# A change to a kernel

A Trainium2 kernel in raw Bass. Each change is traced through the code before it is run; then its result is given, and at the end why.

## The inputs

From the reference program:

~~~python
D_MODEL = 1024
BATCH = 1
SEQ = 1024
DEPTH = 1
HEAD_DIM = 64
N_ATT_HEADS = 6
N_KV_GROUPS = 2
ATT_WIDTH = N_ATT_HEADS * HEAD_DIM
KV_WIDTH = N_KV_GROUPS * HEAD_DIM
N_IDX_HEADS = 8
IDX_DIM = 32
TOPK_MAX = 256
Q_BLOCK = 128
CONV_CHANNELS = 384
SHORT_CONV_K = 3
N_CROSS_HEADS = 4
CROSS_WIDTH = N_CROSS_HEADS * HEAD_DIM
MEM_LEN = 256
N_BRANCHES = 3
D_FF = 2816
FFN_CONV_K = 3
ROPE_THETA = 500000.0
ROPE_FRACTION = 4
NORM_EPS = 1e-6
PROJ_SIZES = (ATT_WIDTH, KV_WIDTH, KV_WIDTH, N_IDX_HEADS * IDX_DIM, IDX_DIM, N_IDX_HEADS,
              3 * CONV_CHANNELS, CROSS_WIDTH, N_BRANCHES * D_MODEL)
PROJ_WIDTH = sum(PROJ_SIZES)
N_MIXERS = 2
N_MEM = 256
MEM_HEADS = 4
MEM_HD = 64
SB_HEADS = 12
SB_HD = 64
SB_BLOCK = 128
HG_HEADS = 6
HG_DK = 128
HG_DV = 128
HG_CHUNK = 64
D_FF_2 = 4 * D_MODEL
D_MIX = SB_HEADS * SB_HD + MEM_HEADS * MEM_HD
SB_PROJ = 3 * SB_HEADS * SB_HD + MEM_HEADS * MEM_HD
N_LAYERS_A = (DEPTH + N_MIXERS - 1) // N_MIXERS
LN_EPS = 1e-5
def setup_inputs(seed=0):
    out = dict(first_inputs(seed))
    for name, value in second_inputs(seed + 1).items():
        if name != "x":
            out[name + "_2"] = value
    return out
def setup_inputs(seed=0):
    import zlib
    import numpy as np
    out = dict(_drawn_inputs(seed))
    spreads = {}
    factors = {'b_gate': 8.0, 'g_mem': 8.0, 'g_ffn': 4.074, 'g_final': 2.702, 'ln_ffn_b_2': 2.782}
    for name, (base, spread) in spreads.items():
        noise = np.random.default_rng([zlib.crc32(name.encode()), seed]).standard_normal(out[name].shape)
        drawn = base * np.exp(spread * noise) if base else spread * noise
        out[name] = __import__('jax').numpy.asarray(drawn.astype(out[name].dtype))
    for name, factor in factors.items():
        out[name] = (out[name] * factor).astype(out[name].dtype)
    return out
~~~

## The kernel

This version passes the check below. Parts that the changes do not touch are left out, as marked.

~~~python
from contextlib import ExitStack
import numpy as np
import concourse.bass as bass
from concourse import mybir
F32 = mybir.dt.float32
F32R = mybir.dt.float32r
ACT = mybir.ActivationFunctionType
ALU = mybir.AluOpType
AX = mybir.AxisListType
P = 128
S = 1024
D = 1024
KB = D // P
TB = S // P
MEM = 256
HD = 64
ATT_H, GROUPS = 6, 2
IDX_H, IDX_D = 8, 32
TOPK = 256
# ... lines 20 to 26 left out
SCALE = HD ** -0.5
IDX_SCALE = (IDX_H * IDX_D) ** -0.5
NEG = -1e30
TAKEN = -3e38
# ... lines 31 to 37 left out
T_MEM = 8
T_CONV = 14
T_GATE = 23
# ... lines 41 to 78 left out
def logits_at(s, j):
    first, last = DSA_X0[s - 2] - 1, DSA_X0[s - 1] - 2
# ... lines 81 to 90 left out
    step, half, rows = (HD, HD // 8, P) if t >= T_K else (IDX_D, IDX_D // 8, IDX_D if t == T_KI else P)
# ... lines 92 to 120 left out
def cols(h):
    return slice(0, S) if h is None else slice(512 * h, 512 * h + 512)
def place(norm, k, h):
    ps = pieces(norm)
    return ps.index((k, h)) if (k, h) in ps else ps.index((k, None))
def squares_before(norm, k=0, h=None):
    return sum(len(pieces(n)) for n in range(1, norm)) + (place(norm, k, h) if k else 0)
def added_before(norm, k=0, h=None):
    return (sum(1 <= p[0] < KB - 1 for n in range(1, norm) for p in pieces(n))
            + (sum(1 <= p[0] < KB - 1 for p in pieces(norm)[:place(norm, k, h)]) if k else 0))
def summed_before(norm, k=0, h=None):
# ... lines 132 to 137 stand in the diff
    body(0)
    with eng.Fori(1, n) as i:
        body(i)
def build(nc, io, out):
    with ExitStack() as ctx:
        base = (nc.sbuf_base + 31) // 32 * 32
        def at(name, shape, dtype, kib):
            return nc.alloc_sbuf_tensor_at(name, shape, dtype, offset=base + int(kib * 1024))
        def sem(name):
            return ctx.enter_context(nc.semaphore(name))
# ... lines 148 to 152 left out
        a_hi = at("a_hi", [P, KB, S], F32R, 24)
        a_lo = at("a_lo", [P, KB, S], F32R, 56)
        T = at("T", [P, 4, S], F32, 88)
        mats = {name: at(name, [P, P], F32, kib) for name, kib in MATRICES.items()}
        ident, ones = mats["ident"], mats["ones"]
# ... lines 158 to 161 left out
        Y0 = 112
        k_f = at("k_f", [P, S], F32, Y0)
        q_f = at("q_f", [P, 3, S], F32, Y0 + 4)
        v_f = at("v_f", [P, TB, P], F32, Y0 + 16)
        score = at("score", [P, score_at(TB)], F32, Y0 + 20)
        rope_tab = at("rope_tab", [P, 4, S], F32, Y0 + 20)
        x_in = at("x_in", [P, KB, S], F32, Y0 + 38)
        qi_f = at("qi_f", [P, 2, S], F32, Y0 + 38)
        ki_f = at("ki_f", [P, S], F32, Y0 + 46)
        qc_f = at("qc_f", [P, 2, S], F32, Y0 + 98)
        x_squares = at("x_squares", [P, KB, 512], F32, Y0 + 74)
# ... lines 173 to 184 stand in the diff
        yc_hi = at("yc_hi", [P, 3, S], F32R, Y0 + 74)
        yc_lo = at("yc_lo", [P, 3, S], F32R, Y0 + 86)
        gates = at("gates", [P, 4, S], F32, Y0 + 38)
        ya_f = at("ya_f", [P, 3, S], F32, Y0 + 38)
        ya_hi = at("ya_hi", [P, 3, S], F32R, Y0 + 58)
        ya_lo = at("ya_lo", [P, 3, S], F32R, Y0 + 70)
        back = at("back", [P, 4, S], F32, Y0 + 82)
        kk_hi = [at(f"kk_hi{g}", [P, S], F32R, Y0 + (98, 102)[g]) for g in range(GROUPS)]
        kk_lo = [at(f"kk_lo{g}", [P, S], F32R, Y0 + (106, 54)[g]) for g in range(GROUPS)]
# ... lines 194 to 210 left out
        def par(name, k=0):
            return small[:, SMALL[name] + k:SMALL[name] + k + 1]
        own_sum, own_total, own_square = tiny[:, 232:240], tiny[:, 240:248], tiny[:, 248:256]
        row_max, neg_max = tiny[:, 0:8], tiny[:, 8:16]
        row_least = neg_max
        row_sum, inv_sum = tiny[:, 16:24], tiny[:, 24:32]
        std, rstd = tiny[:, 32:40], tiny[:, 40:48]
        best = tiny[:, 48:96].rearrange("p (b e) -> p b e", e=8)
        taps_act, taps_dve = tiny[:, 96:96 + 6 * FG], tiny[:, 128:128 + 6 * FG]
        wi_f = tiny[:, 160:160 + TB * IDX_H].rearrange("p (i h) -> p i h", h=IDX_H)
        dense = ctx.enter_context(nc.psum_tensor("dense", [P, 2, S], F32))
        side = ctx.enter_context(nc.psum_tensor("side", [P, 2, S], F32))
        weights_loaded = [sem(f"weights_loaded{r}") for r in range(RAW)]
        weights_rounded, weights_split = sem("weights_rounded"), sem("weights_split")
        tile_done, first_done = sem("tile_done"), sem("first_of_two_done")
        sums_free = pair("sums_free")
# ... lines 227 to 239 left out
        parts = {n: (sem(n + "_rounded"), sem(n + "_split")) for n in (
            "h", "mem", "ym", "yc", "ya", "merged", "h2", "hidden", "x2", "mem2", "y2", "x3", "hidden2")}
        yc_ready = sem("conv_out_ready")
# ... lines 243 to 248 left out
        mturned = sem("mem_values_turned")
        lg_ready, lg_max, lg_exp, lg_p = sem("logits_ready"), sem("row_max_ready"), sem("exp_ready"), sem("probs_ready")
        lg_t, lg_tc, lg_o, lg_oc = (sem("probs_turned"), sem("probs_copied"), sem("heads_ready"), sem("heads_copied"))
# ... lines 252 to 257 left out
        conv_used = sem("conv_gate_used")
# ... lines 259 to 301 left out
        def emptied(eng, u, i=0, per=0):
            eng.wait_ge(sums_free[u % 2], i * (per // 2) + (u // 2 + 1))
# ... lines 304 to 312 left out
        def meet(eng, me, count):
            count[0] += 1
            eng.drain().then_inc(met[me], 1)
            for other in met:
                if other != me:
                    eng.wait_ge(met[other], count[0])
# ... lines 319 to 414 left out
        def _(pe):
            met_n = [0]
            def halves(psum, s, width=S):
                return [psum[:, s, c:min(c + 512, width)] for c in range(0, width, 512)]
            def product(slot, outs, hi, lo, blocks, at_block=0, ready=None, begin=0, end=True, order=range(KB)):
                for b in range(begin, blocks):
                    k = order[b]
                    w = slice(P * (at_block + k), P * (at_block + k) + P)
                    stop = end and b == blocks - 1
                    if ready is not None:
                        pe.wait_ge(ready, b + 1)
                    for c, o in enumerate(outs):
                        x = slice(c * 512, c * 512 + o.shape[-1])
                        pe.matmul(o, w_hi[:, slot, w], hi[:, k, x], start=b == 0, stop=False)
                        pe.matmul(o, w_hi[:, slot, w], lo[:, k, x], start=False, stop=False)
                    for c, o in enumerate(outs):
                        x = slice(c * 512, c * 512 + o.shape[-1])
                        last = pe.matmul(o, w_lo[:, slot, w], hi[:, k, x], start=False, stop=stop)
                return last
            def tile(t, u, hi=a_hi, lo=a_lo, blocks=KB, width=S, at_block=0, ready=None, i=0, per=(0, 0),
                     done=tile_done):
                s = u % 2
                if u >= 2:
                    pe.wait_ge(sums_free[s], i * (per[1] // 2) + u // 2)
                pe.wait_ge(weights_split, i * per[0] + (t + 1))
                product(t % 2, halves(dense, s, width), hi, lo, blocks, at_block, ready).then_inc(done, 1)
# ... lines 441 to 463 left out
            def first_two(t, u, ready, sums=None, spread=None, sums_at=2, spread_at=6, lag=4):
                for n in range(KB + lag):
# ... lines 466 to 469 left out
                    for m in range(2):
# ... lines 471 to 473 left out
                        if b == 0:
                            if u + m >= 2:
                                pe.wait_ge(sums_free[(u + m) % 2], (u + m) // 2)
                            pe.wait_ge(weights_split, t + m + 1)
# ... lines 478 to 480 left out
                for m in range(2):
# ... lines 482 to 485 left out
                    last.then_inc(tile_done, 1)
# ... lines 487 to 509 left out
            def last_two(norm, t, u, sums):
                for m in range(2):
                    pe.wait_ge(sums_free[(u + m) % 2], (u + m) // 2)
                    pe.wait_ge(weights_split, t + m + 1)
                    half_product(t + m, half_bank(norm, KB - 2 + m, 0), a_hi, a_lo, 0, 0, KB, KB).then_inc(half_tile, 1)
# ... lines 515 to 517 left out
                half_product(t, o, a_hi, a_lo, 1, 3, KB, KB).then_inc(tile_done, 1)
                spread(norm, 0)
                half_product(t + 1, half_bank(norm, KB - 1, 1), a_hi, a_lo, 1, 0, KB, KB).then_inc(tile_done, 1)
# ... lines 521 to 525 left out
            def memory_spread():
                pe.wait_ge(mem_diag, 1)
                pe.matmul(side[:, 1, 0:MEM], ones[:, :], T[:, 2, 0:MEM], start=True, stop=True).then_inc(mem_spread, 1)
# ... lines 529 to 531 left out
            for t in range(T_KI, T_MEM):
# ... lines 533 to 537 left out
                if t == 2:
                    pe.wait_ge(sums_free[0], 1)
                    pe.wait_ge(weights_split, t + 1)
                    product(0, halves(dense, 0), a_hi, a_lo, KB // 2, end=False)
                    memory_spread()
                    product(0, halves(dense, 0), a_hi, a_lo, KB, begin=KB // 2).then_inc(tile_done, 1)
                    pe.wait_ge(mem_scaled, KB)
                    emptied(pe, T_KI)
                    for b in range(TB):
                        last = pe.matmul(side[:, 0, b * IDX_H:b * IDX_H + IDX_H], T[:, 0, b * P:b * P + P],
                                         small[:, SMALL["pick_wi"]:SMALL["pick_wi"] + IDX_H], start=True, stop=True,
                                         skip_group_check=True)
                    last.then_inc(wi_turned, 1)
            def memory_block(t, b):
                if b == 0:
                    pe.wait_ge(sums_free[t % 2], t // 2)
                    pe.wait_ge(weights_split, t + 1)
# ... lines 555 to 557 left out
                if b == KB - 1:
                    last.then_inc(tile_done, 1)
# ... lines 560 to 563 left out
            for b in range(TB):
                last = pe.transpose(side[:, 1, b * P:b * P + P], T[:, T_V % 2, b * P:b * P + P], ident[:, :])
            last.then_inc(att_v_turned, 1)
            pe.wait_ge(idx_split, 1 + IDX_H)
            for n in range(IDX_STEPS):
                i, h = TOPK // P + n // IDX_H, n % IDX_H
                q = slice(i * P - TOPK, i * P - TOPK + P)
                if n >= 2:
                    pe.wait_ge(rel_ready, n - 1)
                if n == 1:
                    pe.wait_ge(att_v_taken, 1)
                for c in range(0, P * (i + 1), 512):
                    e = min(P * (i + 1), c + 512)
                    last = pe.matmul(side[:, n % 2, c:e], qi_stack[0:STACK, h, q], ki_stack[0:STACK, c:e], start=True, stop=True)
                last.then_inc(idx_ready, 1)
                m = n + BEFORE_INDEX
                if m < IDX_STEPS:
                    memory_block(T_MEM + m // KB, m % KB)
            pe.wait_ge(rel_ready, IDX_STEPS)
# ... lines 583 to 589 stand in the diff
            def memory(u_kv, qc, n0):
                emptied(pe, u_kv + 2)
                emptied(pe, u_kv + 3)
                for mt in range(2):
                    for j in range(2):
                        last = pe.transpose(side[:, 0, mt * MEM + j * P:mt * MEM + j * P + P],
                                            vm_t[:, j, mt * P:mt * P + P], ident[:, :])
                last.then_inc(mturned, 1)
                meet(pe, "pe", met_n)
                for n in range(TB + 2):
                    if n < TB:
                        if n >= 2:
                            pe.wait_ge(lg_exp, n0 + n - 1)
                        for h in range(4):
                            o = 512 * (h % 2) + MEM * (h // 2)
                            r = slice(HD * (h % 2), HD * (h % 2) + HD)
                            last = pe.matmul(side[:, n % 2, o:o + MEM], qc[r, h // 2, n * P:n * P + P], km_f[r, h // 2, :],
                                             start=h < 2, stop=True, skip_group_check=True)
                        last.then_inc(lg_ready, 1)
                    if 1 <= n <= TB:
                        probs_turn(n - 1, n0, KB)
                    if n >= 2:
                        b = n - 2
                        pe.wait_ge(lg_tc, n0 + b + 1)
                        for h in range(4):
                            q = 2 * (h % 2) + h // 2
                            for mt in range(2):
                                last = pe.matmul(dense[:, b % 2, h * P:h * P + P], vm_f[:, mt, h // 2 * P:h // 2 * P + P],
                                                 T[:, 2 + b % 2, (2 * q + mt) * P:(2 * q + mt) * P + P],
# ... lines 619 to 627 stand in the diff
                        t = T_GATE + 4 * j + c
                        if c < 3:
                            tile(t, t, i=i, per=(8, 8))
# ... lines 631 to 637 stand in the diff
                            product(t % 2, halves(side, j), ym_hi, ym_lo, 2, at_block=3).then_inc(tile_done, 1)
            repeat(pe, 4, gate_blocks)
            pe.wait_ge(k_low, GROUPS)
            for s in range(2):
                pe.wait_ge(branch_free[s], 4)
                emptied(pe, T_ATT - 2 + s)
            def att_logits(n):
                s, j = n // REP, n % REP
                i, g = DSA_PLAN[s]
                pe.wait_ge(q_low, s + 1)
                if n >= 2:
                    pe.wait_ge(d_least, n - 1)
                for c in range(0, P * (i + 1), 512):
                    e = min(P * (i + 1), c + 512)
                    pe.matmul(side[:, n % 2, c:e], qq[:, s % DSA_QUERIES, j, :], kk_hi[g][:, c:e], start=True, stop=False)
                    last = pe.matmul(side[:, n % 2, c:e], qq[:, s % DSA_QUERIES, j, :], kk_lo[g][:, c:e], start=False, stop=True)
# ... lines 654 to 680 left out
            pe.wait_ge(weights_split, T_ATT + 1)
            pe.wait_ge(parts["ya"][1], TB // 2)
            half_product(T_ATT, dense[:, T_ATT % 2, cols(0)], ya_hi, ya_lo, 0, 0, 3, 3)
            pe.wait_ge(d_taken, DSA_STEPS)
            pe.wait_ge(parts["ya"][1], TB)
            half_product(T_ATT, dense[:, T_ATT % 2, cols(1)], ya_hi, ya_lo, 1, 0, 3, 3).then_inc(first_done, 1)
            for n in range(KB // 2):
# ... lines 688 to 692 left out
                product(t % 2, halves(side, n % 2), ya_hi, ya_lo, 3, at_block=3).then_inc(tile_done, 1)
# ... lines 694 to 699 left out
            def feed(t0, u0, ups, hidden, blocks, per, begin, n0, halve=False):
                def group(i):
# ... lines 702 to 708 left out
                    pe.wait_ge(weights_split, i * per[0] + (t + 1))
                    for m in range(2):
                        u = u0 + ups + m
                        pe.wait_ge(sums_free[u % 2], i * (per[1] // 2) + u // 2)
                        if m == 0:
                            pe.wait_ge(hidden, i * blocks + (n0 + blocks - 1))
                        product(t % 2, halves(dense, u % 2), b_hi, b_lo, blocks - 1, m * blocks, end=False)
                    pe.wait_ge(hidden, i * blocks + (n0 + blocks))
                    for m in range(2):
                        product(t % 2, halves(dense, (u0 + ups + m) % 2), b_hi, b_lo, blocks, m * blocks, begin=blocks - 1
                                ).then_inc(tile_done if m else first_done, 1)
# ... lines 720 to 740 left out
            def project(p, c, half, begin, end):
                t = T_SB + 3 * p + c
                if begin == 0:
                    if half == 0:
                        pe.wait_ge(weights_split, t + 1)
# ... lines 746 to 789 left out
            def values(u):
                head, kind, b = u // HEAD_STEPS, u % HEAD_STEPS // 4, 3 - u % 4
                c0, kb = P * b if kind < 2 else 0, b + 4 * (kind == 1)
                first = u % 4 == 0 and kind < 2
# ... lines 794 to 800 left out
                pe.matmul(o, sv[:, head % 3, kb, :], wt_lo[:, u % 2, c0:512], start=False, stop=group_end(u) is not None,
                          skip_group_check=True).then_inc(pv_done, 1)
# ... lines 803 to 857 left out
        def _(act):
            met_n = [0]
# ... lines 860 to 874 left out
            def high(norm, k, h, src, which):
                act.wait_ge(scaled, KB * (2 * norm + h) + k + 1)
                act.activation(a_hi[:, k, cols(h)], src[:, cols(h)], ACT.Copy).then_inc(parts[which][0], 1)
            def shift(norm, k, h, bias, which):
                act.wait_ge(scaled, KB * (2 * norm + h) + k + 1)
                act.activation(x_res[:, k, cols(h)], third(k)[:, cols(h)], ACT.Identity, bias=par(bias, k)).then_inc(shifted, 1)
                act.drain()
                if which is None:
                    act.dma_start(out[:, k, cols(h)], x_res[:, k, cols(h)]).then_inc(out_stored, 16)
                else:
                    act.activation(a_hi[:, k, cols(h)], x_res[:, k, cols(h)], ACT.Copy).then_inc(parts[which][0], 1)
# ... lines 886 to 907 left out
            def swap_rows(t):
                act.drain()
# ... lines 910 to 922 left out
            for t in range(T_KI, T_MEM):
                act.wait_ge(tile_done, t + 1)
                if t >= 2:
                    act.wait_ge(roped, t - 1)
                act.activation(T[:, t % 2, :], dense[:, t % 2, :], ACT.Copy).then_inc(sums_free[t % 2], 1)
                if t < T_V and t != 1:
                    swap_rows(t)
                if t == 1:
                    act.wait_ge(mem_own, 1)
                    act.activation(std[:, 0:2], own_sum[:, 0:2], ACT.Sqrt, bias=EPS_RMS, scale=1.0 / D).then_inc(mem_std, 1)
                    for k in range(KB):
                        act.wait_ge(mem_scaled, k + 1)
                        act.activation(m_hi[:, k, :], m_in[:, k, :], ACT.Copy).then_inc(parts["mem"][0], 1)
# ... lines 936 to 938 left out
            def memory_copy(t, u, n, qc):
                act.wait_ge(tile_done, t + 1)
                dst, width = (km_f[:, n, :], MEM) if n < 2 else (vm_t[:, n - 2, :], MEM) if n < 4 else (qc[:, n - 4, :], S)
                act.activation(dst, dense[:, u % 2, 0:width], ACT.Copy).then_inc(sums_free[u % 2], 1)
            for n in range(IDX_STEPS):
# ... lines 944 to 951 left out
                act.activation(T[:, n % 2, 0:P * (i + 1)], side[:, n % 2, 0:P * (i + 1)], ACT.Relu).then_inc(rel_ready, 1)
# ... lines 953 to 955 left out
            def memory(yf, y0, n0):
                meet(act, "act", met_n)
                for n in range(TB + 2):
                    if n < TB:
                        act.wait_ge(lg_max, n0 + n + 1)
                        if n >= 2:
                            act.wait_ge(lg_t, n0 + n - 1)
                        for q in range(4):
                            e = 4 * (n % 2) + q
                            last = act.activation(T[:, n % 2, q * MEM:q * MEM + MEM], side[:, n % 2, q * MEM:q * MEM + MEM],
                                                  ACT.Exp, bias=neg_max[:, e:e + 1], scale=SCALE,
                                                  accum_out=row_sum[:, e:e + 1])
                        last.then_inc(lg_exp, 1)
                    if 1 <= n <= TB:
                        copy_turned(n - 1, n0, S)
                    if n >= 2:
                        b = n - 2
                        act.wait_ge(lg_o, n0 + b + 1)
                        heads = dense[:, b % 2, 0:512].rearrange("p (j e q) -> p j e q", j=2, e=2)
                        for e in range(2):
                            r = slice(HD * e, HD * e + HD)
                            last = act.activation(yf[r, y0:y0 + 2, b * P:b * P + P], heads[r, :, e, :], ACT.Copy)
                        last.then_inc(lg_oc, 1)
            def copy_turned(n, n0, width):
                act.wait_ge(lg_t, n0 + n + 1)
# ... lines 981 to 991 stand in the diff
                    act.wait_ge(d_ready, REP * (s - DSA_QUERIES + 1))
                act.activation(qq[group_rows(g), s % DSA_QUERIES, :, :], q_f[group_rows(g), :, i * P:i * P + P], ACT.Copy,
                               scale=-SCALE).then_inc(q_high, 1)
            for g in range(GROUPS):
# ... lines 996 to 1009 stand in the diff
            def gate_blocks(i):
                first = isinstance(i, int)
                for j in range(2):
                    t = T_GATE + 4 * j
                    for c in range(3):
                        b = SMALL["b_gate"] + 3 * j + c
                        act.activation(bias_now[:, :], small[:, b:b + 1] if first else small[:, bass.ds(i * 6 + b, 1)], ACT.Copy)
                        act.drain()
                        act.wait_ge(tile_done, i * 8 + (t + c + 1))
                        dst = T[:, j, :] if c == 0 else gates[:, 2 * j + c - 1, :]
                        if not first and c == 0:
                            act.wait_ge(gate_spilled[j], i * 16)
                        if not first and c == 1:
                            act.wait_ge(part_spilled[j], i * 16)
                        act.activation(dst, dense[:, (t + c) % 2, :], ACT.Sigmoid, bias=bias_now[:, :]
                                       ).then_inc(sums_free[(t + c) % 2], 1)
                        act.drain()
                        if c == 0:
                            act.dma_start(spill_gate[bass.ds(i * 2 + j, 1)].rearrange("a p s -> p (a s)")
                                          if not first else spill_gate[j], T[:, j, :]).then_inc(gate_spilled[j], 16)
                    act.wait_ge(part_ready, i * 2 + (j + 1))
                    act.dma_start(spill_part[bass.ds(i * 2 + j, 1)].rearrange("a p s -> p (a s)")
                                  if not first else spill_part[j], gates[:, 2 * j, :]).then_inc(part_spilled[j], 16)
# ... lines 1033 to 1037 left out
            def exponentials(n):
                e = n % 8
                act.wait_ge(d_least, n + 1)
                act.activation(strip_of(n), strip_of(n), ACT.Exp, bias=row_least[:, e:e + 1], scale=-1.0,
                               accum_out=row_sum[:, e:e + 1]).then_inc(d_exp, 1)
# ... lines 1043 to 1047 left out
            for x in range(len(DSA_TURNS) + DSA_LAG + 1):
                if x < len(DSA_TURNS):
# ... lines 1050 to 1052 left out
                    act.activation(pt[:, x % 4, :], att_turn_bank(x), ACT.Copy).then_inc(d_copied, 1)
# ... lines 1054 to 1072 left out
            for j in range(KB):
# ... lines 1074 to 1076 left out
                act.activation(a_hi[:, j, :], T[:, j % 2, :], ACT.Copy).then_inc(parts["merged"][0], 1)
# ... lines 1078 to 1081 left out
            act.activation(m_hi[:, :, :], m_in[:, :, :], ACT.Copy).then_inc(parts["mem2"][0], 1)
# ... lines 1083 to 1099 left out
            def gated(i, t0, n_f, f0, per):
                cols = SMALL["taps_ff"] + 6 * f0
                act.drain()
                act.activation(taps_act[:, 0:6 * n_f], small[:, bass.ds(i * (6 * FG) + cols, 6 * n_f)]
                               if not isinstance(i, int) else small[:, cols:cols + 6 * n_f], ACT.Copy)
                act.drain()
                for f in range(n_f):
                    for c in range(2):
                        t = t0 + 2 * f + c
                        u = gu[0] + 2 * f + c
                        act.wait_ge(tile_done, i * per + (t + 1))
# ... lines 1111 to 1113 left out
                        act.activation(T[:, slot, :], dense[:, u % 2, :], ACT.Copy,
                                       scale=taps_act[:, 6 * f + 3 * c + 2:6 * f + 3 * c + 3]).then_inc(tap_ready, 1)
# ... lines 1116 to 1155 left out
            def take_q(p, half):
# ... lines 1157 to 1161 left out
                for e in range(2):
                    if 2 * p + e >= 3:
                        act.wait_ge(z_ready, HEAD_STEPS * (2 * p + e - 2))
                    for d in range(2):
                        last = act.activation(qs_hi[HD * d:HD * d + HD, (2 * p + e) % 3, x], src[HD * e:HD * e + HD, :], ACT.Copy,
                                              scale=SCALE)
# ... lines 1168 to 1275 left out
        def _(dve):
            met_n = [0]
# ... lines 1278 to 1337 left out
            def low(dst, k, src, which, n):
                dve.wait_ge(parts[which][0], n)
                dve.tensor_tensor(dst[1], src, dst[0].bitcast(F32), ALU.subtract).then_inc(parts[which][1], 1)
# ... lines 1341 to 1368 left out
            dve.drain()
# ... lines 1370 to 1380 left out
            def rotate(t, dst, rows=P):
# ... lines 1382 to 1385 left out
                dve.drain()
                return dve.tensor_tensor(dst, dst, T[r, other, :], ALU.add)
            def stack_low(t):
                if t == T_KI:
                    dve.wait_ge(idx_round, 1)
                    dve.tensor_tensor(ki_stack[2 * IDX_D:STACK, :], ki_f[0:IDX_D, :], ki_stack[0:IDX_D, :].bitcast(F32),
                                      ALU.subtract).then_inc(idx_split, 1)
                    return
                for h in range(4):
                    n = 4 * (t - T_QI) + h
                    dve.wait_ge(idx_round, n + 2)
                    dve.tensor_tensor(qi_stack[IDX_D:2 * IDX_D, n, :], qi_f[IDX_D * h:IDX_D * h + IDX_D, t - T_QI, TOPK:S],
                                      qi_stack[0:IDX_D, n, :].bitcast(F32), ALU.subtract).then_inc(idx_split, 1)
# ... lines 1399 to 1401 left out
            dve.drain().then_inc(roped, 1)
# ... lines 1403 to 1408 left out
            dve.tensor_copy(v_f[:, :, :], side[:, 1, :].rearrange("p (b d) -> p b d", d=P)).then_inc(att_v_taken, 1)
            dve.memset(score[:, 0:score_at(2)], 0.0)
            for n in range(IDX_STEPS):
                i, h = TOPK // P + n // IDX_H, n % IDX_H
                w = P * (i + 1)
                sc = score[:, score_at(i):score_at(i) + w]
                dve.wait_ge(rel_ready, n + 1)
                if h == 0:
                    dve.tensor_scalar(sc, T[:, n % 2, 0:w], wi_f[:, i, h:h + 1], None, ALU.mult).then_inc(rel_used, 1)
                else:
                    dve.drain()
                    dve.scalar_tensor_tensor(sc, T[:, n % 2, 0:w], wi_f[:, i, h:h + 1], sc, ALU.mult, ALU.add
                                             ).then_inc(rel_used, 1)
            dve.drain()
# ... lines 1423 to 1426 left out
            dve.drain()
            def topk_round():
                for i in range(TOPK // P, TB):
                    dve.max(best[:, i - TOPK // P, :], score[:, score_at(i):score_at(i + 1)])
                dve.drain()
                for i in range(TOPK // P, TB):
                    sc = score[:, score_at(i):score_at(i + 1)]
                    dve.match_replace(sc, best[:, i - TOPK // P, :], sc, TAKEN)
                dve.drain()
            def memory(n0, layer):
                dve.wait_ge(mturned, layer + 1)
                dve.tensor_copy(vm_f[:, :, :], side[:, 0, 0:512].rearrange("p (m d) -> p m d", m=2))
                meet(dve, "dve", met_n)
                for n in range(TB):
                    e = 4 * (n % 2)
                    dve.wait_ge(lg_ready, n0 + n + 1)
                    dve.tensor_reduce(row_max[:, e:e + 4], side[:, n % 2, :].rearrange("p (q m) -> p q m", q=4), AX.X,
                                      ALU.max)
                    dve.drain()
                    dve.tensor_scalar(neg_max[:, e:e + 4], row_max[:, e:e + 4], -SCALE, None, ALU.mult
                                      ).then_inc(lg_max, 1)
                    dve.wait_ge(lg_exp, n0 + n + 1)
                    dve.reciprocal(inv_sum[:, e:e + 4], row_sum[:, e:e + 4])
                    dve.drain()
                    for q in range(4):
# ... lines 1452 to 1461 stand in the diff
                dve.scalar_tensor_tensor(qq[group_rows(1 - g), s % DSA_QUERIES, :, :], q_f[group_rows(g), :, i * P:i * P + P], -SCALE,
                                         qq[group_rows(g), s % DSA_QUERIES, :, :].bitcast(F32), ALU.mult, ALU.subtract
                                         ).then_inc(q_low, 1)
            for g in range(GROUPS):
                dve.wait_ge(k_round, g + 1)
                for half in (g, 1 - g):
# ... lines 1468 to 1493 stand in the diff
                for j in range(2):
                    t = T_GATE + 4 * j
                    for _ in range(4 if isinstance(i, int) and j else 3):
                        topk_round()
                    g1, g2 = gates[:, 2 * j, :], gates[:, 2 * j + 1, :]
                    dve.wait_ge(sums_free[(t + 2) % 2], i * 4 + ((t + 2) // 2 + 1))
                    dve.wait_ge(sums_free[(t + 1) % 2], i * 4 + ((t + 1) // 2 + 1))
                    dve.wait_ge(first_done, i * 2 + (j + 1))
                    dve.tensor_tensor(g1, dense[:, (t + 3) % 2, :], g1, ALU.mult).then_inc(sums_free[(t + 3) % 2], 1)
                    dve.wait_ge(tile_done, i * 8 + (t + 4))
                    dve.tensor_tensor(g2, side[:, j, :], g2, ALU.mult).then_inc(branch_free[j], 1)
                    dve.drain()
                    dve.tensor_tensor(g1, g1, g2, ALU.add).then_inc(part_ready, 1)
            repeat(dve, 4, gate_blocks)
            def mask(n):
                s, e = n // REP, n % 8
                i = DSA_PLAN[s][0]
                sc = score[:, score_at(i):score_at(i + 1)]
                if i >= TOPK // P and n % (REP * GROUPS) == 0:
                    dve.tensor_scalar(sc, sc, TAKEN / 2, -NEG, ALU.is_gt, ALU.mult)
                    dve.drain()
# ... lines 1515 to 1517 left out
                dve.tensor_tensor_reduce(out=strip_of(n), in0=side[:, n % 2, 0:P * (i + 1)], in1=sc, scale=1.0, scalar=-TAKEN,
                                         op0=ALU.add, op1=ALU.min, accum_out=row_least[:, e:e + 1]).then_inc(d_least, 1)
            def normalise(n):
# ... lines 1521 to 1523 left out
                dve.drain()
                dve.tensor_scalar(strip_of(n), strip_of(n), inv_sum[:, e:e + 1], None, ALU.mult).then_inc(d_probs, 1)
# ... lines 1526 to 1537 left out
            for j in range(KB + 1):
                if j < KB:
# ... lines 1540 to 1546 left out
                    else:
                        dve.wait_ge(tile_done, t + 1)
                    dve.tensor_tensor(T[:, j % 2, :], src, back[:, 2 * (j % 2), :], ALU.mult
                                      ).then_inc(sums_free[t % 2] if j % 2 == 0 else att_free[m % 2], 1)
                    dve.drain()
# ... lines 1552 to 1558 left out
            def evict_half(norm, k, h, u, add):
                c = cols(h)
                if h is None:
                    add(k, c, dense[:, u % 2, :]).then_inc(sums_free[u % 2], 1)
# ... lines 1563 to 1565 left out
                add(k, c, half_bank(norm, k, h)).then_inc(half_evicted if h == 0 else sums_free[u % 2], 1)
            def add_out(k, h):
                if k % (KB // 2) == 0:
                    dve.wait_ge(x_back, 32 if k else 16)
                if h != 0:
                    dve.wait_ge(tile_done, T_WO + k + 1)
# ... lines 1572 to 1845 left out
        at = 0
# ... lines 1847 to 1914 left out
    for n, half in ((0, 4), (2, 8)):
# ... lines 1916 to 1955 left out
~~~

## The check

Each version is built for the chip and then run in the instruction-level simulator with its race detector on. The run must end, and the outputs must be finite and agree with the reference within bounds. A version can fail by a data race, a semaphore race, a deadlock, NaN or inf, wrong values, a read of memory that it has not written, or a refusal by the build. The simulator fills memory that was never written with NaN and refuses most reads of bytes that still belong to an earlier tile.

## Change 1, to the kernel above

~~~diff
--- before.py
+++ after.py
@@ -132,6 +132,11 @@
     return added_before(norm, k, h) - added_before(3)
 def halves_before(norm, k=0):
     return sum(NORM_SPLIT[n] for n in range(1, norm)) + (k - (KB - NORM_SPLIT[norm]) if k else 0)
+CONV_TILES = 9
+TOPK_OPS = 2 * (TB - TOPK // P)
+TOPK_CONV = 7
+def topk_before(c):
+    return 8 + (TOPK_CONV * TOPK_OPS - 8) * c // CONV_TILES
 def score_at(i):
     return P * (i * (i + 1) // 2)
 def repeat(eng, n, body):
@@ -173,12 +178,12 @@
         mem_squares = at("mem_squares", [P, KB, MEM], F32, Y0 + 90)
         m_hi = at("m_hi", [P, KB, MEM], F32R, Y0 + 74)
         m_lo = at("m_lo", [P, KB, MEM], F32R, Y0 + 82)
-        ym_f = at("ym_f", [P, 2, S], F32, Y0 + 74)
+        mem_probs = at("mem_probs", [P, 4, S], F32, Y0 + 38)
         ym_hi = at("ym_hi", [P, 2, S], F32R, Y0 + 58)
         ym_lo = at("ym_lo", [P, 2, S], F32R, Y0 + 66)
-        km_f = at("km_f", [P, 2, MEM], F32, Y0 + 90)
-        vm_f = at("vm_f", [P, 2, MEM], F32, Y0 + 92)
-        vm_t = at("vm_t", [P, 2, MEM], F32, Y0 + 94)
+        km_f = at("km_f", [P, 2, MEM], F32, Y0 + 94)
+        vm_f = at("vm_f", [P, 2, MEM], F32, Y0 + 96)
+        vm_t = at("vm_t", [P, 2, MEM], F32, Y0 + 90)
         m_in = at("m_in", [P, KB, MEM], F32, Y0 + 98)
         ki_stack = at("ki_stack", [P, S], F32R, Y0 + 106)
         qi_stack = at("qi_stack", [P, IDX_H, IDX_S], F32R, Y0 + 50)
@@ -583,7 +588,7 @@
             def probs_turn(n, n0, blocks):
                 pe.wait_ge(lg_p, n0 + n + 1)
                 if n >= 2:
-                    pe.wait_ge(lg_oc, n0 + n - 1)
+                    pe.wait_ge(lg_oc, n - 1)
                 for b in range(blocks):
                     last = pe.transpose(dense[:, n % 2, b * P:b * P + P], T[:, n % 2, b * P:b * P + P], ident[:, :])
                 last.then_inc(lg_t, 1)
@@ -619,9 +624,50 @@
                                                  start=h == 0 and mt == 0, stop=mt == 1, skip_group_check=True)
                         last.then_inc(lg_o, 1)
                 meet(pe, "pe", met_n)
-            memory(T_MEM, qc_f, 0)
-            for t in range(T_CONV, T_GATE):
-                tile(t, t)
+            def memory_logits(n):
+                pe.wait_ge(lg_exp, n) if n else pe.wait_ge(sums_free[1], (T_CONV - 1) // 2 + 1)
+                for h in range(4):
+                    o, r = 512 * (h % 2) + MEM * (h // 2), slice(HD * (h % 2), HD * (h % 2) + HD)
+                    last = pe.matmul(side[:, 0, o:o + MEM], qc_f[r, h // 2, n * P:n * P + P], km_f[r, h // 2, :],
+                                     start=h < 2, stop=True, skip_group_check=True)
+                last.then_inc(lg_ready, 1)
+            def memory_turn(n):
+                pe.wait_ge(lg_p, n + 1)
+                if n:
+                    pe.wait_ge(parts["ym"][1], n)
+                for b in range(KB):
+                    last = pe.transpose(side[:, 1, b * P:b * P + P], mem_probs[:, n % 2, b * P:b * P + P], ident[:, :])
+                last.then_inc(lg_t, 1)
+            def memory_values(n):
+                pe.wait_ge(lg_tc, n + 1)
+                for h in range(4):
+                    q = 2 * (h % 2) + h // 2
+                    for mt in range(2):
+                        last = pe.matmul(side[:, 1, h * P:h * P + P], vm_f[:, mt, h // 2 * P:h // 2 * P + P],
+                                         mem_probs[:, 2 + n % 2, (2 * q + mt) * P:(2 * q + mt) * P + P],
+                                         start=h == 0 and mt == 0, stop=mt == 1, skip_group_check=True)
+                last.then_inc(lg_o, 1)
+            for c in range(CONV_TILES):
+                t = T_CONV + c
+                pe.wait_ge(sums_free[t % 2], t // 2)
+                pe.wait_ge(weights_split, t + 1)
+                product(t % 2, halves(dense, t % 2), a_hi, a_lo, 3, end=False)
+                if c:
+                    memory_turn(c - 1)
+                product(t % 2, halves(dense, t % 2), a_hi, a_lo, 6, begin=3, end=False)
+                if c:
+                    memory_values(c - 1)
+                else:
+                    emptied(pe, T_MEM + 2)
+                    emptied(pe, T_MEM + 3)
+                    for mt in range(2):
+                        for j in range(2):
+                            last = pe.transpose(side[:, 1, mt * MEM + j * P:mt * MEM + j * P + P],
+                                                vm_t[:, j, mt * P:mt * P + P], ident[:, :])
+                    last.then_inc(mturned, 1)
+                if c < TB:
+                    memory_logits(c)
+                product(t % 2, halves(dense, t % 2), a_hi, a_lo, KB, begin=6).then_inc(tile_done, 1)
             def gate_blocks(i):
                 for j in range(2):
                     for c in range(4):
@@ -631,7 +677,7 @@
                         else:
                             if isinstance(i, int) and j == 0:
                                 pe.wait_ge(parts["yc"][1], 3)
-                                pe.wait_ge(parts["ym"][1], 2)
+                                pe.wait_ge(parts["ym"][1], TB)
                             tile(t, t, hi=yc_hi, lo=yc_lo, blocks=3, i=i, per=(8, 8), done=first_done)
                             if not isinstance(i, int):
                                 pe.wait_ge(branch_free[j], i)
@@ -981,11 +1027,45 @@
                 if n >= 2:
                     act.wait_ge(lg_o, n0 + n - 1)
                 act.activation(T[:, 2 + n % 2, 0:width], dense[:, n % 2, 0:width], ACT.Copy).then_inc(lg_tc, 1)
-            memory(ym_f, 0, 0)
-            act.drain()
-            for k in range(2):
-                act.activation(ym_hi[:, k, :], ym_f[:, k, :], ACT.Copy).then_inc(parts["ym"][0], 1)
-            meet(act, "act", met_n)
+            def memory_exponentials(n):
+                act.wait_ge(lg_max, n + 1)
+                if n >= 2:
+                    act.wait_ge(lg_t, n - 1)
+                for q in range(4):
+                    e = 4 * (n % 2) + q
+                    last = act.activation(mem_probs[:, n % 2, q * MEM:q * MEM + MEM], side[:, 0, q * MEM:q * MEM + MEM],
+                                          ACT.Exp, bias=neg_max[:, e:e + 1], scale=SCALE, accum_out=row_sum[:, e:e + 1])
+                last.then_inc(lg_exp, 1)
+            def memory_turned(n):
+                act.wait_ge(lg_t, n + 1)
+                if n >= 2:
+                    act.wait_ge(lg_o, n - 1)
+                act.activation(mem_probs[:, 2 + n % 2, :], side[:, 1, :], ACT.Copy).then_inc(lg_tc, 1)
+            def memory_high(n):
+                act.wait_ge(lg_o, n + 1)
+                heads = side[:, 1, 0:512].rearrange("p (j e q) -> p j e q", j=2, e=2)
+                for e in range(2):
+                    r = slice(HD * e, HD * e + HD)
+                    last = act.activation(ym_hi[r, :, n * P:n * P + P], heads[r, :, e, :], ACT.Copy)
+                last.then_inc(parts["ym"][0], 1)
+            act.preload_act_table_set("exp_and_others")
+            for c in range(CONV_TILES):
+                t, j = T_CONV + c, c // 3
+                if c:
+                    memory_turned(c - 1)
+                    if c % 3 == 0:
+                        act.wait_ge(yc_ready, j)
+                        act.activation(yc_hi[:, j - 1, :], T[:, 2, :], ACT.Copy).then_inc(parts["yc"][0], 1)
+                    memory_high(c - 1)
+                if c < TB:
+                    memory_exponentials(c)
+                if c % 3 == 0:
+                    act.wait_ge(tile_done, t + 1)
+                    if j:
+                        act.wait_ge(conv_used, j)
+                    act.activation(T[:, 0, :], dense[:, t % 2, :], ACT.Copy).then_inc(sums_free[t % 2], 1)
+            act.wait_ge(yc_ready, 3)
+            act.activation(yc_hi[:, 2, :], T[:, 2, :], ACT.Copy).then_inc(parts["yc"][0], 1)
             def round_queries(s):
                 i, g = DSA_PLAN[s]
                 if s >= DSA_QUERIES:
@@ -996,14 +1076,6 @@
                 for half in (g, 1 - g):
                     last = act.activation(kk_hi[g][group_rows(half), :], k_f[group_rows(g), :], ACT.Copy)
                 last.then_inc(k_round, 1)
-            for j in range(3):
-                t = T_CONV + 3 * j
-                act.wait_ge(tile_done, t + 1)
-                if j:
-                    act.wait_ge(conv_used, j)
-                act.activation(T[:, 0, :], dense[:, t % 2, :], ACT.Copy).then_inc(sums_free[t % 2], 1)
-                act.wait_ge(yc_ready, j + 1)
-                act.activation(yc_hi[:, j, :], T[:, 2, :], ACT.Copy).then_inc(parts["yc"][0], 1)
             act.wait_ge(parts["yc"][1], 3)
             for s in range(DSA_QUERIES):
                 round_queries(s)
@@ -1452,10 +1524,81 @@
                         pq = T[:, n % 2, q * MEM:q * MEM + MEM]
                         last = dve.tensor_scalar(pq, pq, inv_sum[:, e + q:e + q + 1], None, ALU.mult)
                     last.then_inc(lg_p, 1)
-            memory(0, 0)
-            for k in range(2):
-                low((ym_hi[:, k, :], ym_lo[:, k, :]), k, ym_f[:, k, :], "ym", k + 1)
-            meet(dve, "dve", met_n)
+            def topk_op(n):
+                half, i = n // (TB - TOPK // P) % 2, TOPK // P + n % (TB - TOPK // P)
+                if n % (TB - TOPK // P) == 0:
+                    dve.drain()
+                sc = score[:, score_at(i):score_at(i + 1)]
+                if half == 0:
+                    dve.max(best[:, i - TOPK // P, :], sc)
+                else:
+                    dve.match_replace(sc, best[:, i - TOPK // P, :], sc, TAKEN)
+            def memory_max(n):
+                e = 4 * (n % 2)
+                dve.wait_ge(lg_ready, n + 1)
+                dve.tensor_reduce(row_max[:, e:e + 4], side[:, 0, :].rearrange("p (q m) -> p q m", q=4), AX.X, ALU.max)
+                dve.drain()
+                dve.tensor_scalar(neg_max[:, e:e + 4], row_max[:, e:e + 4], -SCALE, None, ALU.mult).then_inc(lg_max, 1)
+            def memory_normalise(n):
+                e = 4 * (n % 2)
+                dve.wait_ge(lg_exp, n + 1)
+                dve.reciprocal(inv_sum[:, e:e + 4], row_sum[:, e:e + 4])
+                dve.drain()
+                for q in range(4):
+                    pq = mem_probs[:, n % 2, q * MEM:q * MEM + MEM]
+                    last = dve.tensor_scalar(pq, pq, inv_sum[:, e + q:e + q + 1], None, ALU.mult)
+                last.then_inc(lg_p, 1)
+            def memory_low(n):
+                dve.wait_ge(parts["ym"][0], n + 1)
+                heads = side[:, 1, 0:512].rearrange("p (j e q) -> p j e q", j=2, e=2)
+                for e in range(2):
+                    r, q = slice(HD * e, HD * e + HD), slice(n * P, n * P + P)
+                    last = dve.tensor_tensor(ym_lo[r, :, q], heads[r, :, e, :], ym_hi[r, :, q].bitcast(F32), ALU.subtract)
+                last.then_inc(parts["ym"][1], 1)
+            def conv_products(j):
+                t = T_CONV + 3 * j
+                emptied(dve, t)
+                dve.wait_ge(tile_done, t + 2)
+                dve.tensor_tensor(T[:, 1, :], dense[:, (t + 1) % 2, :], T[:, 0, :], ALU.mult
+                                  ).then_inc(sums_free[(t + 1) % 2], 1)
+                dve.drain().then_inc(conv_used, 1)
+                dve.tensor_scalar(T[:, 2, :], T[:, 1, :], par("taps_short", 3 * j + 2), None, ALU.mult)
+                for d in (1, 2):
+                    dve.drain()
+                    dve.scalar_tensor_tensor(T[:, 2, d:S], T[:, 1, 0:S - d], par("taps_short", 3 * j + 2 - d), T[:, 2, d:S],
+                                             ALU.mult, ALU.add)
+            def conv_outputs(j):
+                t = T_CONV + 3 * j
+                dve.drain()
+                dve.wait_ge(tile_done, t + 3)
+                dve.tensor_tensor(T[:, 2, :], dense[:, (t + 2) % 2, :], T[:, 2, :], ALU.mult
+                                  ).then_inc(sums_free[(t + 2) % 2], 1)
+                dve.drain().then_inc(yc_ready, 1)
+            for n in range(topk_before(0)):
+                topk_op(n)
+            dve.wait_ge(mturned, 1)
+            dve.tensor_copy(vm_f[:, :, :], side[:, 1, 0:512].rearrange("p (m d) -> p m d", m=2))
+            for c in range(CONV_TILES):
+                j = c // 3
+                if c < TB:
+                    memory_max(c)
+                if c:
+                    memory_low(c - 1)
+                first = topk_before(c)
+                for n in range(first, first + 2):
+                    topk_op(n)
+                if c < TB:
+                    memory_normalise(c)
+                if c % 3 == 0 and c:
+                    low((yc_hi[:, j - 1, :], yc_lo[:, j - 1, :]), j - 1, T[:, 2, :], "yc", j)
+                if c % 3 == 1:
+                    conv_products(j)
+                if c % 3 == 2:
+                    conv_outputs(j)
+                for n in range(first + 2, topk_before(c + 1)):
+                    topk_op(n)
+            low((yc_hi[:, 2, :], yc_lo[:, 2, :]), 2, T[:, 2, :], "yc", 3)
+            dve.drain()
             def split_queries(s):
                 i, g = DSA_PLAN[s]
                 dve.wait_ge(q_high, s + 1)
@@ -1468,26 +1611,6 @@
                     last = dve.tensor_tensor(kk_lo[g][group_rows(half), :], k_f[group_rows(g), :],
                                              kk_hi[g][group_rows(g), :].bitcast(F32), ALU.subtract)
                 last.then_inc(k_low, 1)
-            for j in range(3):
-                t = T_CONV + 3 * j
-                with dve.Fori(0, 3 if j == 2 else 2):
-                    topk_round()
-                emptied(dve, t)
-                dve.wait_ge(tile_done, t + 2)
-                dve.tensor_tensor(T[:, 1, :], dense[:, (t + 1) % 2, :], T[:, 0, :], ALU.mult
-                                  ).then_inc(sums_free[(t + 1) % 2], 1)
-                dve.drain().then_inc(conv_used, 1)
-                dve.tensor_scalar(T[:, 2, :], T[:, 1, :], par("taps_short", 3 * j + 2), None, ALU.mult)
-                for d in (1, 2):
-                    dve.drain()
-                    dve.scalar_tensor_tensor(T[:, 2, d:S], T[:, 1, 0:S - d], par("taps_short", 3 * j + 2 - d), T[:, 2, d:S],
-                                             ALU.mult, ALU.add)
-                dve.drain()
-                dve.wait_ge(tile_done, t + 3)
-                dve.tensor_tensor(T[:, 2, :], dense[:, (t + 2) % 2, :], T[:, 2, :], ALU.mult
-                                  ).then_inc(sums_free[(t + 2) % 2], 1)
-                dve.drain().then_inc(yc_ready, 1)
-                low((yc_hi[:, j, :], yc_lo[:, j, :]), j, T[:, 2, :], "yc", j + 1)
             for s in range(DSA_QUERIES):
                 split_queries(s)
             def gate_blocks(i):
~~~

### Trace

1. Hunks in order.
   - Constants: `TOPK_OPS` = 12, `TOPK_CONV` = 7, and `topk_before`.
   - Addresses: `ym_f` goes. `mem_probs` takes Y0+38..54. `vm_t` moves to Y0+90, `km_f` to Y0+94, `vm_f` to Y0+96.
   - `probs_turn` waits on `lg_oc` without `n0`.
   - PE: the first memory attention is woven into conv tiles 14..22, with logits in `side[:,0]` and turns and values in `side[:,1]`.
   - The `ym` wait becomes `TB`.
   - ACT: new memory functions, a table preload, and moved conv copies.
   - DVE: the top-k rounds are unrolled into ops, with memory and conv work between them. Each of the three engines loses two `meet` calls.

2. Do the new addresses collide? `mem_probs` is 4*4 KiB, Y0+38..54. It covers `qi_f` (38..46), `ki_f` (46..50) and the first 4 KiB of `qi_stack` (50..74). ACT's first write waits `lg_max` 1, which follows `lg_ready` 1. PE issues that after all index matmuls and after `rel_ready, IDX_STEPS`. DVE's stacked splits precede its index loop. `ym_hi` and `ym_lo` (58..74) sit over `qi_stack` too, and are written only after `lg_o`. `gates` (38..54) is written by ACT after `tile_done` of gate tiles, which PE finishes after `memory_values(7)`.

3. `yc_lo` spans 86..98: plane 0 is 86..90, plane 1 is 90..94, plane 2 is 94..98. Is `km_f` or `vm_f` overwritten while live? Plane 0 is written at c=3, over `m_lo`, whose last reader is a tile before 14. Plane 1 is written at c=6, over `vm_t`, read only at c=0. Plane 2 covers `km_f` (94..96) and `vm_f` (96..98). Its `low(...,2,...)` stands after the loop, behind `memory_low(7)`, which waits `parts["ym"][0]` 8, hence `lg_o` 8. The last reads are therefore over. `mem_squares` (90..98) held all three small buffers' range before. Its users run ahead of `mem_own`, which ACT waits for at t=1.

4. PSUM `side[:,0]`. `memory_logits(n)` waits `lg_exp` n. ACT has then read n-1, and it had waited `lg_max`, after DVE's reduce. At n=0 PE waits `sums_free[1]` 7, tile 13's copy; tile 12's is covered by `sums_free[0]` 7 at tile 14. No two engines share the bank.

5. PSUM `side[:,1]`. At c=0 the transposes of `vm_t` go to columns 0..511, and DVE copies them to `vm_f` after `mturned`. `memory_turn(0)` overwrites at c=1 after `lg_p` 1, a later DVE instruction behind a drain. Then `lg_tc` 1 precedes the values, `lg_o` 1 precedes `memory_high`, `ym[0]` 1 precedes `memory_low`, and `ym[1]` n holds `memory_turn(n)`. The chain is complete for n=0, 4 and 7. The values' first matmul starts the bank with `h == 0 and mt == 0`. The PSUM page of the Trainium skill says this clears the bits of that bank, so later heads overwrite in disjoint columns and mt=1 accumulates. The dense group open across these matmuls is in other banks, so its bits stay.

6. `mem_probs` slots. Exp(n) waits `lg_t` n-1, so transpose n-2 is done; copy(n) into slot 2+n%2 waits `lg_o` n-1, so values n-2 are done. `row_sum` of n-2 was read before `lg_p`, hence before that `lg_t`. `neg_max` is rewritten at n after DVE waited `lg_exp` n.

7. Do the engines block each other? At c=0 PE gives `mturned` and `lg_ready` 1, and DVE gives `lg_max` 1. ACT gives `lg_exp` 1, DVE gives `lg_p` 1, PE ends tile 14, and ACT copies it. At c=1 PE turns 0 and ACT copies it. Values 0 and logits 1 follow, DVE maxes 1, and ACT's `memory_high(0)` frees `memory_low(0)`. `conv_products(0)` waits `tile_done` 16 and `sums_free[0]` 8, both coming.
   At c=3 ACT waits `yc_ready` 1, given at the end of DVE's c=2 on `tile_done` 17, which PE reaches in c=2. PE's turn 2 needs `lg_p` 3, already issued before `conv_outputs(0)`. At c=8 tile 22 needs `sums_free[0]` 11: 7 plus tiles 14, 16, 18 and 20. ACT evicts tile 20 at c=6. Gate tile 23 needs `sums_free[1]` 11, reached with tile 21 at DVE's c=7. There is no cycle.

8. Conv buffers in `T`. `T[:,0]` at c=0 follows `lg_max` 1, which DVE issues after its index loop and a drain. Later rewrites wait `conv_used`. Could `T[:,2]` be overwritten at c=4 before ACT reads it at c=3? `low` at c=3 waits `parts["yc"][0]` 1 and precedes `conv_products(1)`. ACT's gate writes to `T` wait `parts["yc"][1]` 3. In-place tap steps each have a drain.

9. Top-k: `topk_before` gives 8, 16, 24, 33, 41, 50, 58, 67, 75, 84, so 84 ops = 7 rounds, equal to the removed 2+2+3. With the gate blocks (7+18 = 25) the sum is 32 rounds of 8, which is 256. `topk_op` drains at each multiple of 6, so max and replace are separated both ways, and the trailing `dve.drain()` closes round 7.

10. Semaphores for the second use. `lg_ready`, `lg_max`, `lg_exp`, `lg_p`, `lg_t`, `lg_tc` and `lg_o` each still advance 8, and `mturned` advances 1. `lg_oc` advances 0, which matches the wait `n - 1`. The removed meets number two on each of PE, ACT and DVE, so later counts agree. Any other user of `met` or `lg_oc` is left out.

11. Operands. `memory_low` has one PSUM and one SBUF input on the same partitions. `heads[r, :, e, :]` is [64,2,128], like `ym_hi[r, :, q]`. ACT and DVE write only SBUF. `km_f` and `qc_f` start at matching partitions 0 or 64. `product` with ranges 0..3, 3..6 and 6..8 starts only at b=0 and stops at b=7. Exp and Copy are in the preloaded set. Whether `preload_act_table_set` has other users is left out.

12. `qc_f` (98..106) is overwritten by `kk_hi` only after ACT's wait for `yc_ready` 3, past logits 7. `kk_lo` lies on `ki_stack` and on Y0+54..58, above `mem_probs`.

13. No fault was found. The riskiest new access is `yc_lo` plane 2 over `km_f` and `vm_f`, closed by `dve.wait_ge(parts["ym"][0], n + 1)` in `memory_low(7)`. The remaining risk lies in unprinted users of `met` and `lg_oc`. The forecast is that the version passes.

Verdict before the run: it passes the check (chance of passing: 85 in 100).

### Result

The version passed the check. It also gave the right result on a Trainium2 chip.

## Why change 1 passed

A near version deadlocked:

~~~text
DeadlockException: Deadlock detected!
simulate(): machine quiescent with 41 timeline(s) still parked — deadlock:
  core 0 I-12191: parked on SemWait { wait: SyncWait { sync_type: semaphore, id: 192, ant_name: Some("probs_turned"), wait_mode: sem_ge_imm, wait_value: Some(11), wait_reg: None }, receive_overhead_ns: 4 }
  core 0 I-15658: parked on SemWait { wait: SyncWait { sync_type: semaphore, id: 188, ant_name: Some("logits_ready"), wait_mode: sem_ge_imm, wait_value: Some(13), wait_reg: None }, receive_overhead_ns: 7 }
[cut]
~~~

From that version to this one:

~~~diff
--- before.py
+++ after.py
@@ -589,5 +589,5 @@
                 pe.wait_ge(lg_p, n0 + n + 1)
                 if n >= 2:
-                    pe.wait_ge(lg_oc, n0 + n - 1)
+                    pe.wait_ge(lg_oc, n - 1)
                 for b in range(blocks):
                     last = pe.transpose(dense[:, n % 2, b * P:b * P + P], T[:, n % 2, b * P:b * P + P], ident[:, :])
~~~

The easiest break was the second use of `memory`. The removed call `memory(ym_f, 0, 0)` incremented `lg_oc` 8 times. The new first attention does not: `memory_high` increments `parts["ym"][0]` instead. The other logits semaphores (`lg_ready`, `lg_t` and the rest) still advance 8. So `pe.wait_ge(lg_oc, n - 1)` must count from 0 while its neighbours keep `n0`.

The near version kept `n0 + n - 1`. With `n0` = 8 (that call is not printed, but both message values fit it), `probs_turn(2)` waits for 9. Only `heads_copied` 1 can have been given by then, and 8 is the most that the call gives in all. PE at n=3 has issued its logits, so `logits_ready` is 12, and it stops in `probs_turn(2)`. ACT in `copy_turned(2)` then waits `probs_turned` 8+2+1 = 11, and DVE at n=4 waits `logits_ready` 8+4+1 = 13. Both are the printed waits. PE's own parked wait is cut, so naming it is likely rather than shown.

With `n - 1` the wait is 1 at n=2, met by ACT's copy of block 0, and 6 at n=7. The deciding rule comes from the code: a wait's target must count the increments that the program still makes.

The trace in hindsight. The forecast was right. Step 10 decided it: "`lg_oc` advances 0, which matches the wait `n - 1`", beside seven semaphores whose counts are carried over. Recounting gives the same top-k bounds (8 to 84), 7+25 = 32 rounds, and `sums_free` targets of 7 and 11. Step 13 put the greatest risk on `yc_lo` plane 2, while the near version broke on the `lg_oc` target. Steps 10 and 11 left open unprinted users of `met`, `lg_oc` and the table preload; the pass in the simulator and the right result on the chip settle those for this version.

To carry over. When one of two uses of a shared routine is replaced by code that signals differently, recount each semaphore's increments before the remaining use, and check every `n0`-offset wait against its own count.
